# A change to a kernel

A Trainium2 kernel in Tile. Each change is traced through the code before it is run; then its result is given, and at the end why.

## The inputs

From the reference program:

~~~python
D_MODEL = 1024
BATCH = 1
SEQ = 1024
DEPTH = 1
MEM_LEN = 256
HD = 64
SB_HEADS = 8
FOX_HEADS = 8
MEM_HEADS = 4
MEM_HD = 128
D_SB = SB_HEADS * HD
D_FOX = FOX_HEADS * HD
D_MEM = MEM_HEADS * MEM_HD
N_BRANCH = 3
D_FF = 4 * D_MODEL
BLOCK_Q = 128
EPS = 1e-6
NEG_INF = -1e30
SPLITS = (D_SB, D_SB, D_SB, D_FOX, D_FOX, D_FOX, FOX_HEADS, D_MEM, N_BRANCH * D_MODEL)
D_IN = sum(SPLITS)
kernel_name = "hybrid_stickbreak_fox_memory_block"
_drawn_inputs = setup_inputs
def setup_inputs(seed: int = 0) -> dict:
    key = jax.random.key(seed)
    ks = jax.random.split(key, 20)
    def w(k, shape, fan_in):
        return jax.random.normal(k, shape, jnp.float32) * fan_in ** -0.5
    def gain(k, shape):
        return 1.0 + 0.02 * jax.random.normal(k, shape, jnp.float32)
    L = DEPTH
    return {
        "x": jax.random.normal(ks[0], (BATCH, SEQ, D_MODEL), jnp.float32),
        "mem": jax.random.normal(ks[1], (BATCH, MEM_LEN, D_MODEL), jnp.float32),
        "g_mix_norm": gain(ks[2], (L, D_MODEL)),
        "g_mem_norm": gain(ks[3], (L, D_MODEL)),
        "w_in": w(ks[4], (L, D_MODEL, D_IN), D_MODEL),
        "b_forget": 3.0 + 0.5 * jax.random.normal(ks[5], (L, FOX_HEADS), jnp.float32),
        "g_fox_q": gain(ks[6], (L, HD)),
        "g_fox_k": gain(ks[7], (L, HD)),
        "g_mem_q": gain(ks[8], (L, MEM_HD)),
        "g_mem_k": gain(ks[9], (L, MEM_HD)),
        "w_mem_kv": w(ks[10], (L, D_MODEL, 2 * D_MEM), D_MODEL),
        "w_branch_sb": w(ks[11], (L, D_SB, D_MODEL), D_SB),
        "w_branch_fox": w(ks[12], (L, D_FOX, D_MODEL), D_FOX),
        "w_branch_mem": w(ks[13], (L, D_MEM, D_MODEL), D_MEM),
        "w_out": w(ks[14], (L, D_MODEL, D_MODEL), D_MODEL),
        "g_mlp_norm": gain(ks[15], (L, D_MODEL)),
        "w_ff_up": w(ks[16], (L, D_MODEL, D_FF), D_MODEL),
        "w_ff_down": w(ks[17], (L, D_FF, D_MODEL), D_FF),
    }
def setup_inputs(seed=0):
    import zlib
    import numpy as np
    out = dict(_drawn_inputs(seed))
    spreads = {}
    factors = {'g_mix_norm': 5.439,
     'g_mem_norm': 8.0,
     'g_fox_q': 8.0,
     'g_fox_k': 8.0,
     'g_mem_q': 8.0,
     'g_mem_k': 8.0,
     'g_mlp_norm': 9.261}
    for name, (base, spread) in spreads.items():
        noise = np.random.default_rng([zlib.crc32(name.encode()), seed]).standard_normal(out[name].shape)
        drawn = base * np.exp(spread * noise) if base else spread * noise
        out[name] = __import__('jax').numpy.asarray(drawn.astype(out[name].dtype))
    for name, factor in factors.items():
        out[name] = (out[name] * factor).astype(out[name].dtype)
    return out
~~~

## The kernel

This version passes the check below. Parts that the changes do not touch are left out, as marked.

~~~python
from contextlib import ExitStack
import numpy as np
import concourse.bacc as _bacc
import concourse.bass as bass
import concourse.tile as tile
from concourse import mybir
from concourse.bass_utils import run_bass_kernel_spmd as _run
from concourse.masks import make_identity
from concourse._compat import with_exitstack
F32 = mybir.dt.float32
F32R = mybir.dt.float32r
I32 = mybir.dt.int32
AF = mybir.ActivationFunctionType
ALU = mybir.AluOpType
AX = mybir.AxisListType
P = 128
S = 1024
D = 1024
KD = D // P
ST = S // P
MEM = 256
HD = 64
DFF = 4096
EPS = 1e-6
NEG = -1e30
WS = 4 * 264
C_SBQ, C_SBK, C_SBV = 0, 512, 1024
C_FXQ, C_FXK, C_FXV = 1536, 2048, 2560
C_F, C_MQ, C_G = 3072, 3080, 3592
def f32(ap):
    return ap.bitcast(F32)
# ... lines 32 to 52 left out
):
    nc = tc.nc
    uid = [0]
    def nm(s):
        uid[0] += 1
        return f"{s}{uid[0]}"
    class Pool:
        def __init__(self, name, side=None, **tags):
            self.tags = tags
            self.cm = tc.tile_pool(name=name, bufs=1, reuse_waits="tile",
                                   **({"side": side} if side else {}))
            self.p = self.cm.__enter__()
        def t(self, tag, shape, dt=F32):
            return self.p.tile(shape, dt, tag=tag, name=nm(tag), bufs=self.tags[tag])
        def close(self):
            self.cm.__exit__(None, None, None)
    C = Pool("c", st=24, st16=8, ss=4)
    dram = ctx.enter_context(tc.tile_pool(name="dram", bufs=1, space=bass.MemoryType.DRAM))
    psum = ctx.enter_context(tc.tile_pool(name="ps", bufs=1, space=bass.MemoryType.PSUM))
    PSB = {"pp": 2, "sc": 3, "tr": 2, "pv": 1}
    def bank(tag):
        return psum.tile([P, 512], F32, tag=tag, name=nm(tag), bufs=PSB[tag])
    flip = [0]
    ROT = ("pp", "sc", "sc", "pp", "sc")
    def mmbank():
        flip[0] += 1
        return bank(ROT[flip[0] % 5])
    ident = C.p.tile([P, P], F32, tag="ident", name="ident")
    make_identity(nc, ident)
    tri = C.p.tile([P, P], F32, tag="tri", name="tri")
    nc.gpsimd.memset(tri, 0.0)
    nc.gpsimd.affine_select(out=tri, in_=tri, pattern=[[-1, P]], compare_op=ALU.is_ge,
                            fill=NEG, base=0, channel_multiplier=1)
    sm = C.p.tile([P, 8], F32, tag="sm", name="sm")
    zero, one = sm[:, 0:1], sm[:, 1:2]
    nc.vector.memset(zero, 0.0)
    nc.vector.memset(one, 1.0)
    gq2, gk2, gmq, gmk, bfg = (sm[:, i:i + 1] for i in range(2, 7))
    for h in range(2):
        nc.sync.dma_start(gq2[h * HD:(h + 1) * HD], g_fq)
        nc.sync.dma_start(gk2[h * HD:(h + 1) * HD], g_fk)
    nc.sync.dma_start(gmq, g_mq)
    nc.sync.dma_start(gmk, g_mk)
    nc.sync.dma_start(bfg[:8], b_forget)
    nc.vector.tensor_scalar(gq2, gq2, HD ** -0.5, None, ALU.mult)
    nc.vector.tensor_scalar(gmq, gmq, P ** -0.5, None, ALU.mult)
    o_scr = [dram.tile([512, S], F32, name=f"o_scr{b}", tag=f"o_scr{b}") for b in range(3)]
    gate_scr = dram.tile([3 * D, S], F32, name="gate_scr", tag="gate_scr")
    fq_scr = dram.tile([8, 4, S], F32, name="fq_scr", tag="fq_scr")
    fk_scr = dram.tile([8, 4, S], F32, name="fk_scr", tag="fk_scr")
    def stat(n, dt=F32):
        return (C.t("st", [P, 2], dt) if n <= 2 else C.t("st16", [P, 16], dt))[:, :n]
    def rsqrt(ss, n, inv):
        v = stat(n)
        nc.vector.tensor_scalar(v, ss, inv, EPS, ALU.mult, ALU.add)
        y0 = stat(n, I32)
        nc.vector.tensor_scalar(y0, v.bitcast(I32), -0.5, 1597463007.0, ALU.mult, ALU.add)
        y = y0.bitcast(F32)
        for _ in range(3):
            a = stat(n)
            nc.vector.scalar_tensor_tensor(a, y, -0.5, y, ALU.mult, ALU.mult)
            nc.vector.tensor_tensor(a, a, v, ALU.mult)
            y2 = stat(n)
            nc.vector.scalar_tensor_tensor(y2, a, 1.5, y, ALU.add, ALU.mult)
            y = y2
        return y
    def load_w(pieces, kk, n, pool=None):
        pool = pool or W
        raw = W.t("raw", [P, WS])[:, :kk * n].rearrange("p (k n) -> p k n", n=n)
        for off, src in pieces:
            m = src.shape[1]
            nc.sync.dma_start(raw[:, :, off:off + m], src.rearrange("(k p) n -> p k n", p=P))
        hi = pool.t("whi", [P, WS], F32R)[:, :kk * n].rearrange("p (k n) -> p k n", n=n)
        lo = pool.t("wlo", [P, WS], F32R)[:, :kk * n].rearrange("p (k n) -> p k n", n=n)
        nc.scalar.activation(hi, raw, AF.Copy)
        nc.vector.tensor_tensor(lo, raw, f32(hi), ALU.subtract)
        return hi, lo
    def mm3(ps, pairs):
        n = len(pairs)
        for i, ((lh, ll), (rh, rl)) in enumerate(pairs):
            nc.tensor.matmul(ps, lh, rh, start=(i == 0), stop=False)
            nc.tensor.matmul(ps, lh, rl, start=False, stop=False)
            nc.tensor.matmul(ps, ll, rh, start=False, stop=(i == n - 1))
    def normed_T(xt, gb, hi, lo, c0, scratch):
        ss = stat(1)
        xs = scratch()
        nc.scalar.activation(xs, xt, AF.Square, accum_out=ss)
        r = rsqrt(ss, 1, 1.0 / D)
        nc.vector.scalar_tensor_tensor(xs, xt, r, gb, ALU.mult, ALU.mult)
        for k4 in range(2):
            tr = bank("tr")
            for j in range(4):
                k = 4 * k4 + j
                nc.tensor.transpose(tr[:, j * P:(j + 1) * P], xs[:, k * P:(k + 1) * P], ident)
            tr4 = tr.rearrange("p (k s) -> p k s", s=P)
            h_ = hi[:, 4 * k4:4 * k4 + 4, c0:c0 + P]
            nc.scalar.activation(h_, tr4, AF.Copy)
            nc.vector.tensor_tensor(lo[:, 4 * k4:4 * k4 + 4, c0:c0 + P], tr4, f32(h_), ALU.subtract)
    def g_broadcast(pool, tag, g):
        gb = pool.t(tag, [P, D])
        nc.sync.dma_start(gb, g.partition_broadcast(P))
        return gb
    H = Pool("h", side="right", hi=1, lo=1)
    W = Pool("w", raw=2, whi=3, wlo=3)
    A = Pool("a", v=2, pth=3, ptl=2, e=3, r=2, o=3)
    N = Pool("n0", gb=2, xt=3, xs=3)
    hTh = H.t("hi", [P, KD, S], F32R)
    hTl = H.t("lo", [P, KD, S], F32R)
    vt = A.t("v", [P, 4096], F32R)
    mhh = vt[:, :2048].rearrange("p (k s) -> p k s", k=KD)
    mhl = vt[:, 2048:].rearrange("p (k s) -> p k s", k=KD)
    gb = g_broadcast(N, "gb", g_memn)
    for m in range(2):
        mt = N.t("xt", [P, D])
        nc.sync.dma_start(mt, mem[m * P:(m + 1) * P, :])
        normed_T(mt, gb, mhh, mhl, m * P, lambda: N.t("xs", [P, D]))
    gb = g_broadcast(N, "gb", g_mix)
    for s in range(ST):
        xt = N.t("xt", [P, D])
        nc.sync.dma_start(xt, x[s * P:(s + 1) * P, :])
        normed_T(xt, gb, hTh, hTl, s * P, lambda: N.t("xs", [P, D]))
    N.close()
    B = Pool("b", q=4, q2=4, k1=6, k2=6)
    vt = A.t("v", [P, 4096], F32R)
    mkh = vt[:, 0:1024].rearrange("p (h m) -> p h m", h=4)
    mkl = vt[:, 1024:2048].rearrange("p (h m) -> p h m", h=4)
    mvh = vt[:, 2048:3072].rearrange("p (j e) -> p j e", j=2)
    mvl = vt[:, 3072:4096].rearrange("p (j e) -> p j e", j=2)
    def head_stats(ps, ss, hd):
        sq = A.t("o", [P, 512])[:, :256]
        nc.scalar.activation(sq, ps, AF.Square)
        nc.vector.tensor_reduce(ss, sq.rearrange("p (h d) -> p h d", d=hd), AX.X, ALU.add)
    def natural(w2, hh, hl, s, n=256):
        ps = bank("pp")[:, :n]
        mm3(ps, [((hh[:, k, s * P:(s + 1) * P], hl[:, k, s * P:(s + 1) * P]),
                  (w2[k // 4][0][:, k % 4, :], w2[k // 4][1][:, k % 4, :])) for k in range(KD)])
        return ps
    def halves(w, cols):
        res = []
        for h in range(2):
            rows = slice(h * 512, (h + 1) * 512)
            pieces, off = [], 0
            for c0, n in cols:
                pieces.append((off, w[rows, c0:c0 + n]))
                off += n
            res.append(load_w(pieces, 4, off))
        return res
    for c in range(2):
        w2 = halves(w_kv, [(c * 256, 256)])
        raw = A.t("e", [P, D])[:, :512].rearrange("p (m d) -> p m d", m=2)
        ss = stat(4)
        for m in range(2):
            ps = natural(w2, mhh, mhl, m)
            nc.vector.tensor_copy(raw[:, m, :], ps)
            head_stats(ps, ss[:, 2 * m:2 * m + 2], P)
        r = rsqrt(ss, 4, 1.0 / P)
        raw4 = raw.rearrange("p m (h d) -> p (m h) d", h=2)
        nc.vector.tensor_tensor(raw4, raw4, r.unsqueeze(2).to_broadcast([P, 4, P]), ALU.mult)
        tr = bank("tr")
        for h in range(2):
            for m in range(2):
                nc.tensor.transpose(tr[:, (2 * h + m) * P:(2 * h + m + 1) * P],
                                    raw[:, m, h * P:(h + 1) * P], ident)
        dh = vt[:, 512 * c:512 * c + 512]
        dl = vt[:, 1024 + 512 * c:1024 + 512 * c + 512]
        nc.scalar.activation(dh, tr, AF.Copy, scale=gmk)
        nc.vector.scalar_tensor_tensor(dl, tr, gmk, f32(dh), ALU.mult, ALU.subtract)
    for c in range(2):
        w2 = halves(w_kv, [(512 + c * 256, 256)])
        for m in range(2):
            ps = natural(w2, mhh, mhl, m)
            dh = mvh[:, m, c * 256:(c + 1) * 256]
            nc.scalar.activation(dh, ps, AF.Copy)
            nc.vector.tensor_tensor(mvl[:, m, c * 256:(c + 1) * 256], ps, f32(dh), ALU.subtract)
    def mem_attention(h, half, qh, ql):
        pt_ = A.t("e", [P, D])
        pr = pt_.rearrange("p (t m) -> p t m", m=MEM)
        l = stat(4)
        for t2 in range(2):
            sc = bank("sc")
            for j in range(2):
                t = 2 * t2 + j
                mm3(sc[:, j * MEM:(j + 1) * MEM],
                    [((qh[:, t * P:(t + 1) * P], ql[:, t * P:(t + 1) * P]), (mkh[:, h, :], mkl[:, h, :]))])
            mx = stat(2)
            nc.vector.tensor_reduce(mx, sc.rearrange("p (t m) -> p t m", m=MEM), AX.X, ALU.max)
            nc.vector.tensor_scalar(mx, mx, -1.0, None, ALU.mult)
            for j in range(2):
                t = 2 * t2 + j
                nc.scalar.activation(pr[:, t, :], sc[:, j * MEM:(j + 1) * MEM], AF.Exp,
                                     bias=mx[:, j:j + 1], accum_out=l[:, t:t + 1])
        rl = stat(4)
        nc.vector.reciprocal(rl, l)
        for t in range(4):
            nc.vector.tensor_scalar(pr[:, t, :], pr[:, t, :], rl[:, t:t + 1], None, ALU.mult)
        pv = bank("pv")
        pairs = []
        for j in range(2):
            tr = bank("tr")
            for t in range(4):
                nc.tensor.transpose(tr[:, t * P:(t + 1) * P], pr[:, t, j * P:(j + 1) * P], ident)
            ph = A.t("pth", [P, 512], F32R)
            pl = A.t("ptl", [P, 512], F32R)
            nc.scalar.activation(ph, tr, AF.Copy)
            nc.vector.tensor_tensor(pl, tr, f32(ph), ALU.subtract)
            pairs.append(((mvh[:, j, h * P:(h + 1) * P], mvl[:, j, h * P:(h + 1) * P]), (ph, pl)))
        mm3(pv, pairs)
        ot = A.t("o", [P, 512])
        nc.scalar.activation(ot, pv, AF.Copy)
        nc.sync.dma_start(o_scr[2][h * P:(h + 1) * P, half * 512:(half + 1) * 512], ot)
    def mem_queries():
        for c in range(2):
            w2 = halves(w_in, [(C_MQ + c * 256, 256)])
            for half in range(2):
                raw = A.t("r", [P, D]).rearrange("p (t d) -> p t d", t=4)
                ss = stat(8)
                for t in range(4):
                    ps = natural(w2, hTh, hTl, 4 * half + t)
                    nc.vector.tensor_copy(raw[:, t, :], ps)
                    head_stats(ps, ss[:, 2 * t:2 * t + 2], P)
                r = rsqrt(ss, 8, 1.0 / P)
                raw8 = raw.rearrange("p t (h d) -> p (t h) d", h=2)
                nc.vector.tensor_tensor(raw8, raw8, r.unsqueeze(2).to_broadcast([P, 8, P]), ALU.mult)
                qs = []
                for h in range(2):
                    tr = bank("tr")
                    for t in range(4):
                        nc.tensor.transpose(tr[:, t * P:(t + 1) * P], raw[:, t, h * P:(h + 1) * P], ident)
                    qh = B.t("q", [P, 512], F32R)
                    ql = B.t("q2", [P, 512], F32R)
                    nc.scalar.activation(qh, tr, AF.Copy, scale=gmq)
                    nc.vector.scalar_tensor_tensor(ql, tr, gmq, f32(qh), ALU.mult, ALU.subtract)
                    qs.append((2 * c + h, half, qh, ql))
                yield qs
    def transposed(w, hh, hl, half):
        ps = bank("pp")
        mm3(ps, [((w[0][:, k, :], w[1][:, k, :]),
                  (hh[:, k, half * 512:half * 512 + 512], hl[:, k, half * 512:half * 512 + 512]))
                 for k in range(KD)])
        return ps
    def values(c0, extra=None):
        vt = A.t("v", [P, 4096], F32R).rearrange("p (s h d) -> p s h d", s=ST, h=4)
        w2 = halves(w_in, [(c0, 256 + (8 if extra is not None else 0))])
        for s in range(ST):
            ps = natural(w2, hTh, hTl, s, 264 if extra is not None else 256)
            p4 = ps[:, :256].rearrange("p (h d) -> p h d", h=4)
            nc.scalar.activation(vt[:, s, :, 0:HD], p4, AF.Copy)
            nc.vector.tensor_tensor(vt[:, s, :, HD:P], p4, f32(vt[:, s, :, 0:HD]), ALU.subtract)
            if extra is not None:
                nc.vector.tensor_copy(extra[:, s * 8:(s + 1) * 8], ps[:, 256:264])
            yield vt
    def causal_pv(h4, vt, g, es, ob, oc):
        pv = bank("pv")[:, :256]
        js = list(range(2 * g + 1, -1, -1))
        for b in range(g + 1):
            tr = bank("tr")
            ph = A.t("pth", [P, 512], F32R)
            pl = A.t("ptl", [P, 512], F32R)
            lo_c = 0
            for jj in range(2):
                j = js[2 * b + jj]
                for a in range(2):
                    if j > 2 * g + a:
                        nc.gpsimd.memset(f32(ph[:, 0:P]), 0.0)
                        nc.gpsimd.memset(f32(pl[:, 0:P]), 0.0)
                        lo_c = P
                        continue
                    nc.tensor.transpose(tr[:, jj * 256 + a * P:jj * 256 + (a + 1) * P],
                                        es[a][:, j * P:(j + 1) * P], ident)
            nc.scalar.activation(ph[:, lo_c:], tr[:, lo_c:], AF.Copy)
            nc.vector.tensor_tensor(pl[:, lo_c:], tr[:, lo_c:], f32(ph[:, lo_c:]), ALU.subtract)
            for jj in range(2):
                j = js[2 * b + jj]
                for i, p in enumerate((ph, pl)):
                    nc.tensor.matmul(pv, vt[:, j, h4, :], p[:, jj * 256:(jj + 1) * 256],
                                     start=(b == 0 and jj == 0 and i == 0),
                                     stop=(b == g and jj == 1 and i == 1))
        o = ob[:HD, oc:oc + 256]
        nc.scalar.activation(o, pv[HD:P, :], AF.Copy)
        nc.vector.tensor_tensor(o, o, pv[0:HD, :], ALU.add)
    def chunks(i):
        res, n = [], P * (i + 1)
        for c in range(0, n, 512):
            m = min(512, n - c)
            res.append((c, max(m, 256), m))
        return res
# ... lines 339 to 348 left out
                nc.tensor.matmul(sc, q, h["k1"][ci][:, :m], start=True, stop=False)
                nc.tensor.matmul(sc, q, h["k2"][ci][:, :m], start=False, stop=True)
# ... lines 351 to 361 left out
    def fox_scores(h, g):
        es = []
        for a in range(2):
# ... lines 365 to 367 left out
            q = h["q"][i // 4][:, (i % 4) * P:(i % 4 + 1) * P]
            q2 = h["q2"][i // 4][:68, (i % 4) * P:(i % 4 + 1) * P]
            ch = chunks(i)
            mx, l, scs = stat(2), stat(2), []
            for ci, (c, m, u) in enumerate(ch):
                sc = bank("sc")[:, :m]
                nc.tensor.matmul(sc, q, h["k1"][ci][:, :m], start=True, stop=False)
                nc.tensor.matmul(sc, q2, h["k2"][ci][:68, :m], start=False, stop=True)
                if c + u == n:
                    dg = sc[:, u - P:u]
                    nc.vector.tensor_tensor(dg, dg, tri, ALU.add)
                nc.vector.tensor_reduce(mx[:, ci:ci + 1], sc[:, :u], AX.X, ALU.max)
                scs.append(sc)
            nx = stat(1)
            if len(ch) == 2:
                nc.vector.tensor_tensor(nx, mx[:, 0:1], mx[:, 1:2], ALU.max)
                nc.vector.tensor_scalar(nx, nx, -1.0, None, ALU.mult)
            else:
                nc.vector.tensor_scalar(nx, mx[:, 0:1], -1.0, None, ALU.mult)
            for ci, (c, m, u) in enumerate(ch):
                nc.scalar.activation(e[:, c:c + u], scs[ci][:, :u], AF.Exp, bias=nx,
                                     accum_out=l[:, ci:ci + 1])
# ... lines 390 to 398 left out
    def new_heads(keys):
        return [{k: [None, None] for k in keys} for _ in range(2)]
    def sb_proj(p, heads):
        w = load_w([(0, w_in[:, C_SBQ + p * P:C_SBQ + (p + 1) * P])], 8, P)
        for half in range(2):
            ps = transposed(w, hTh, hTl, half)
            for b in range(2):
                q = heads[b]["q"][half] = B.t("q", [P, 512], F32R)
                src = ps[b * HD:(b + 1) * HD, :]
                nc.scalar.activation(q[:HD], src, AF.Copy)
                nc.vector.tensor_tensor(q[HD:], src, f32(q[:HD]), ALU.subtract)
        yield
        w = load_w([(0, w_in[:, C_SBK + p * P:C_SBK + (p + 1) * P])], 8, P)
        for half in range(2):
            ps = transposed(w, hTh, hTl, half)
            for b in range(2):
                k1 = heads[b]["k1"][half] = B.t("k1", [P, 512], F32R)
                k2 = heads[b]["k2"][half] = B.t("k2", [P, 512], F32R)
                src = ps[b * HD:(b + 1) * HD, :]
                nc.scalar.activation(k1[:HD], src, AF.Copy)
                nc.scalar.activation(k1[HD:], src, AF.Copy)
                nc.vector.tensor_tensor(k2[:HD], src, f32(k1[:HD]), ALU.subtract)
                nc.vector.tensor_tensor(k2[HD:], src, f32(k1[:HD]), ALU.subtract)
        yield
    def fox_proj(p, heads):
        w2 = halves(w_in, [(C_FXQ + p * P, P), (C_FXK + p * P, P)])
        for half in range(2):
            raw = A.t("r", [P, D]).rearrange("p (t d) -> p t d", t=4)
            ss = C.t("ss", [P, 16])
            for t in range(4):
                ps = natural(w2, hTh, hTl, 4 * half + t)
                nc.scalar.activation(raw[:, t, :], ps, AF.Copy)
                head_stats(ps, ss[:, 4 * t:4 * t + 4], HD)
                if t < 3:
                    yield
            r = rsqrt(ss, 16, 1.0 / HD)
            raw16 = raw.rearrange("p t (h d) -> p (t h) d", h=4)
            nc.vector.tensor_tensor(raw16, raw16, r.unsqueeze(2).to_broadcast([P, 16, HD]), ALU.mult)
            trs = []
            for qk in range(2):
                tr = bank("tr")
                for t in range(4):
                    nc.tensor.transpose(tr[:, t * P:(t + 1) * P], raw[:, t, qk * P:(qk + 1) * P], ident)
                g_ = (gq2, gk2)[qk]
                for b in range(2):
                    hs = slice(b * HD, (b + 1) * HD)
                    cols = slice(half * 512, half * 512 + 512)
                    src = tr[hs, :]
                    if qk == 0:
                        q = heads[b]["q"][half] = B.t("q", [P, 512], F32R)
                        q2 = heads[b]["q2"][half] = B.t("q2", [P, 512], F32R)
                        nc.sync.dma_start(f32(q2[HD:HD + 4, :]), fq_scr[2 * p + b, :, cols])
                        nc.scalar.activation(q[:HD], src, AF.Copy, scale=g_[hs])
                        nc.scalar.activation(q2[:HD], src, AF.Copy, scale=g_[hs])
                        nc.vector.scalar_tensor_tensor(q[HD:], src, g_[hs], f32(q[:HD]),
                                                       ALU.mult, ALU.subtract)
                    else:
                        k1 = heads[b]["k1"][half] = B.t("k1", [P, 512], F32R)
                        k2 = heads[b]["k2"][half] = B.t("k2", [P, 512], F32R)
                        nc.sync.dma_start(f32(k2[HD:HD + 4, :]), fk_scr[2 * p + b, :, cols])
                        nc.scalar.activation(k1[:HD], src, AF.Copy, scale=g_[hs])
                        nc.scalar.activation(k1[HD:], src, AF.Copy, scale=g_[hs])
                        nc.vector.scalar_tensor_tensor(k2[:HD], src, g_[hs], f32(k1[:HD]),
                                                       ALU.mult, ALU.subtract)
            yield
    def gates(b, func):
        for n in range(b * KD, (b + 1) * KD):
            w = load_w([(0, w_in[:, C_G + n * P:C_G + (n + 1) * P])], 8, P)
            for half in range(2):
                ps = transposed(w, hTh, hTl, half)
                gt = A.t("o", [P, 512])
                nc.scalar.activation(gt, ps, func)
                nc.sync.dma_start(gate_scr[n * P:(n + 1) * P, half * 512:(half + 1) * 512], gt)
            yield
    def forget_rows(fn):
        y = A.t("r", [P, D])[:8]
        for half in range(2):
            ps = bank("pp")
            for t in range(4):
                s = 4 * half + t
                nc.tensor.transpose(ps[:8, t * P:(t + 1) * P], fn[:, s * 8:(s + 1) * 8], ident)
            nc.vector.tensor_scalar(y[:, half * 512:half * 512 + 512], ps[:8, :], bfg[:8], None, ALU.add)
        e = A.t("r", [P, D])[:8]
        nc.vector.scalar_tensor_tensor(e, y, -1.0, y, ALU.mult, ALU.min)
        nc.scalar.activation(e, e, AF.Exp)
        nc.scalar.activation(e, e, AF.Ln, bias=one[:8])
        nc.vector.scalar_tensor_tensor(y, y, 0.0, e, ALU.min, ALU.subtract)
        nc.vector.tensor_tensor_scan(out=y, data0=y, data1=zero[:8].to_broadcast([8, S]), initial=0.0,
                                     op0=ALU.add, op1=ALU.add)
        for half in range(2):
            cols = slice(half * 512, half * 512 + 512)
            yh = y[:, cols]
            for sgn, dst, r0, o0 in ((1.0, fq_scr, 0, 2), (-1.0, fk_scr, 2, 0)):
                fh = A.t("pth", [P, 512], F32R)[:8]
                fl = A.t("ptl", [P, 512], F32R)[:8]
                nc.scalar.activation(fh, yh, AF.Copy, scale=sgn)
                nc.vector.scalar_tensor_tensor(fl, yh, sgn, f32(fh), ALU.mult, ALU.subtract)
                nc.sync.dma_start(dst[:, r0, cols], f32(fh))
                nc.sync.dma_start(dst[:, r0 + 1, cols], f32(fl))
                on = A.t("pth", [P, 512], F32R)[:8]
                nc.gpsimd.memset(f32(on), 1.0)
                nc.sync.dma_start(dst[:, o0, cols], f32(on))
                nc.sync.dma_start(dst[:, o0 + 1, cols], f32(on))
    class Fill:
        def __init__(self):
            self.q = []
        def add(self, gen, n):
            self.q.append([gen, n])
        def left(self):
            return sum(n for _, n in self.q)
        def step(self, n):
            while n > 0 and self.q:
                try:
                    next(self.q[0][0])
                    self.q[0][1] -= 1
                    n -= 1
                except StopIteration:
                    self.q.pop(0)
        def drain(self):
            while self.q:
                self.step(1)
    def attend(scores, heads, vt, hbase, scr, fills):
        seq = [(b, g) for b in range(2) for g in range(4)]
        es = scores(heads[0], 0)
        ob = None
        for n, (b, g) in enumerate(seq):
            nxt = scores(heads[seq[n + 1][0]], seq[n + 1][1]) if n + 1 < len(seq) else None
            fills(n)
            if g % 2 == 0:
                ob = A.t("o", [P, 512])
            causal_pv((hbase + b) % 4, vt, g, es, ob, (g % 2) * 256)
            if g % 2 == 1:
                r0 = (hbase + b) * HD
                nc.sync.dma_start(scr[r0:r0 + HD, (g // 2) * 512:(g // 2) * 512 + 512], ob[:HD, :])
            es = nxt
    def run(gen):
        last = None
        for last in gen:
            pass
        return last
    holder = {}
    def values_to(key, c0, extra=None):
        for vt in values(c0, extra):
            holder[key] = vt
            yield
    fox_order = (2, 3, 0, 1)
    fn = C.p.tile([P, 64], F32, tag="fn", name="fn")
    heads = new_heads(("q", "k1", "k2"))
    prev = []
    for qs in mem_queries():
# ... lines 549 to 552 left out
    for q_ in prev:
        mem_attention(*q_)
    run(values_to("sb0", C_SBV))
    gate_fill = Fill()
    gate_fill.add(gates(2, AF.Sigmoid), 8)
    gate_fill.add(gates(0, AF.Sigmoid), 8)
    for p in range(4):
        nh = new_heads(("q", "q2", "k1", "k2"))
        late = Fill()
        if p < 3:
            late.add(sb_proj(p + 1, nh), 2)
        else:
            late.add(fox_proj(fox_order[0], nh), 8)
        def fills(n, p=p, late=late):
            if n % 2 == 0:
                gate_fill.step(1)
            if p == 1 and n == 5:
                run(values_to("sb1", C_SBV + 256))
            if p == 3 and n == 1:
                run(values_to("fx1", C_FXV + 256, fn))
                forget_rows(fn)
            if n >= 4:
                late.step((n % 2) if p < 3 else 2)
        attend(sb_scores, heads, holder["sb0" if p < 2 else "sb1"], 2 * p, o_scr[0], fills)
        late.drain()
        heads = nh
    gate_fill.drain()
    order = ((2, 2), (0, 0), (1, 1))
    def branch(bi, gpool, gtag, ttag):
        b, sc_ = order[bi]
        os_ = [None] * 4
        ks = (2, 3, 0, 1)
        for k in ks:
            raw = W.t("raw", [P, WS])[:, :S]
            nc.sync.dma_start(raw, o_scr[sc_][k * P:(k + 1) * P, :])
            oh, ol = O.t("oh", [P, S], F32R), O.t("ol", [P, S], F32R)
            nc.scalar.activation(oh, raw, AF.Copy)
            nc.vector.tensor_tensor(ol, raw, f32(oh), ALU.subtract)
            os_[k] = (oh, ol)
        for d2 in range(4):
            w = load_w([(0, w_br[b][:, d2 * 256:(d2 + 1) * 256])], 4, 256)
            for dd in range(2):
                d = 2 * d2 + dd
                gt = gpool.t(gtag, [P, S])
                nc.sync.dma_start(gt, gate_scr[b * D + d * P:b * D + (d + 1) * P, :])
                if b == 1:
                    nc.scalar.activation(gt, gt, AF.Sigmoid)
                for half in range(2):
                    cols = slice(half * 512, half * 512 + 512)
                    ps = bank("pp") if bi < 2 else mmbank()
                    mm3(ps, [((w[0][:, k, dd * P:(dd + 1) * P], w[1][:, k, dd * P:(dd + 1) * P]),
                              (os_[k][0][:, cols], os_[k][1][:, cols])) for k in ks])
                    a_ = acc[d][:, cols]
                    if bi == 0:
                        nc.vector.tensor_tensor(a_, ps, gt[:, cols], ALU.mult)
                        continue
                    tm = gpool.t(ttag, [P, 512])
                    nc.vector.tensor_tensor(tm, ps, gt[:, cols], ALU.mult)
                    nc.vector.tensor_tensor(a_, a_, tm, ALU.add)
                    if bi == 2:
                        nc.scalar.activation(mh[:, d, cols], a_, AF.Copy)
                        nc.vector.tensor_tensor(ml[:, d, cols], a_, f32(mh[:, d, cols]), ALU.subtract)
            yield
    gate_fill.add(gates(1, AF.Copy), 8)
    for n_, p in enumerate(fox_order):
        nh = new_heads(("q", "q2", "k1", "k2"))
        late = Fill()
        if n_ < 3:
            late.add(fox_proj(fox_order[n_ + 1], nh), 8)
        else:
            gate_fill.drain()
            H.close()
            X = Pool("x", side="right", x=8)
            O = Pool("o", side="right", oh=4, ol=4)
            acc = [X.t("x", [P, S]) for _ in range(KD)]
            late.add(branch(0, A, "r", "o"), 4)
            late.add(branch(1, A, "r", "o"), 4)
        def fills(n, n_=n_, late=late):
            if n_ == 0 and n == 1:
                run(values_to("fx0", C_FXV))
            if n_ < 3:
                if n in (0, 2, 3):
                    gate_fill.step(1)
                if n >= 4:
                    late.step(2)
            else:
                late.step(1)
        attend(fox_scores, heads, holder["fx0" if p < 2 else "fx1"], 2 * p, o_scr[1], fills)
        late.drain()
        heads = nh
    B.close()
    A.close()
    M = Pool("m", h=1, l=1)
    G = Pool("g", gt=3, tmp=2)
    mh = M.t("h", [P, KD, S], F32R)
    ml = M.t("l", [P, KD, S], F32R)
    run(branch(2, G, "gt", "tmp"))
    G.close()
    O.close()
    H2 = Pool("h2", side="right", hi=1, lo=1)
    N = Pool("n", gb=1, xs=1)
    h2h, h2l = H2.t("hi", [P, KD, S], F32R), H2.t("lo", [P, KD, S], F32R)
    gb = g_broadcast(N, "gb", g_mlp)
    xm = []
    for s in range(ST):
        t = X.t("x", [P, D])
        nc.sync.dma_start(t, x[s * P:(s + 1) * P, :])
        xm.append(t)
    for c in range(4):
        w2 = halves(w_out, [(c * 256, 256)])
        for s in range(ST):
            ps = mmbank()[:, :256]
            ts_ = slice(s * P, (s + 1) * P)
            mm3(ps, [((mh[:, k, ts_], ml[:, k, ts_]),
                      (w2[k // 4][0][:, k % 4, :], w2[k // 4][1][:, k % 4, :])) for k in range(KD)])
            a_ = xm[s][:, c * 256:(c + 1) * 256]
            nc.vector.tensor_tensor(a_, a_, ps, ALU.add)
            if c == 3:
                normed_T(xm[s], gb, h2h, h2l, s * P, lambda: N.t("xs", [P, D]))
    N.close()
    M.close()
    U = Pool("u", uh=6, ul=6, t=4, whi=2, wlo=2)
    NF = DFF // P
    us = [None] * NF
    def up(f):
        w = load_w([(0, w_up[:, f * P:(f + 1) * P])], 8, P)
        uh, ul = U.t("uh", [P, S], F32R), U.t("ul", [P, S], F32R)
        for half in range(2):
            cols = slice(half * 512, half * 512 + 512)
            ps = mmbank()
            mm3(ps, [((w[0][:, k, :], w[1][:, k, :]), (h2h[:, k, cols], h2l[:, k, cols]))
# ... lines 684 to 691 left out
        cs = slice(ch * 512, ch * 512 + 512)
        w2 = [load_w([(0, w_down[(4 * fc + 2 * j) * P:(4 * fc + 2 * j + 2) * P, cs])], 2, 512, U)
              for j in range(2)]
# ... lines 695 to 703 left out
    NC_ = NF // 4
# ... lines 705 to 722 left out
def kernel(x, mem, g_mix_norm, g_mem_norm, w_in, b_forget, g_fox_q, g_fox_k, g_mem_q, g_mem_k,
# ... lines 724 to 733 left out
    aps = {k: nc.dram_tensor(k, v.shape, F32, kind="ExternalInput").ap() for k, v in arrays.items()}
    out = nc.dram_tensor("out_0_dram", (S, D), F32, kind="ExternalOutput").ap()
# ... lines 736 to 744 left out
~~~

## The check

Each version is built for the chip and then run in the instruction-level simulator with its race detector on. The run must end, and the outputs must be finite and agree with the reference within bounds. A version can fail by a data race, a semaphore race, a deadlock, NaN or inf, wrong values, a read of memory that it has not written, or a refusal by the build. The simulator fills memory that was never written with NaN and refuses most reads of bytes that still belong to an earlier tile. Tile gives a tile its slot at its first write; tiles of one tag take their slots in the order in which the code first writes them, while other ready work may be reordered; a deadlock over slots is found when the kernel is built. The race detector takes semaphore waits and drains, with what follows from them, as order. Queue order serves between TensorE's matmuls and transposes, except in the row-tile case below; on another engine it does not order a compute instruction's write after an earlier compute instruction's read, whatever the distance. It also counts as data races, when nothing orders them, two engines on one PSUM bank and 32-partition quadrant, reads included; two matmuls from different row tiles of one tiling mode into one bank and quadrant; and two Pool instructions in which different Q7 cores both read or both write the same 16 partitions, the cores being counted from each operand's start partition. A wait on an engine's compute instruction covers its earlier compute instructions. Most reads of SBUF or PSUM bytes last written under another tensor's name are refused, padding included.

## Change 1, to the kernel above

~~~diff
--- before.py
+++ after.py
@@ -88,14 +88,6 @@
     nc.vector.memset(zero, 0.0)
     nc.vector.memset(one, 1.0)
     gq2, gk2, gmq, gmk, bfg = (sm[:, i:i + 1] for i in range(2, 7))
-    for h in range(2):
-        nc.sync.dma_start(gq2[h * HD:(h + 1) * HD], g_fq)
-        nc.sync.dma_start(gk2[h * HD:(h + 1) * HD], g_fk)
-    nc.sync.dma_start(gmq, g_mq)
-    nc.sync.dma_start(gmk, g_mk)
-    nc.sync.dma_start(bfg[:8], b_forget)
-    nc.vector.tensor_scalar(gq2, gq2, HD ** -0.5, None, ALU.mult)
-    nc.vector.tensor_scalar(gmq, gmq, P ** -0.5, None, ALU.mult)
     o_scr = [dram.tile([512, S], F32, name=f"o_scr{b}", tag=f"o_scr{b}") for b in range(3)]
     gate_scr = dram.tile([3 * D, S], F32, name="gate_scr", tag="gate_scr")
     fq_scr = dram.tile([8, 4, S], F32, name="fq_scr", tag="fq_scr")
@@ -133,58 +125,86 @@
             nc.tensor.matmul(ps, lh, rh, start=(i == 0), stop=False)
             nc.tensor.matmul(ps, lh, rl, start=False, stop=False)
             nc.tensor.matmul(ps, ll, rh, start=False, stop=(i == n - 1))
-    def normed_T(xt, gb, hi, lo, c0, scratch):
+    def sum_squares(xt, junk):
         ss = stat(1)
-        xs = scratch()
-        nc.scalar.activation(xs, xt, AF.Square, accum_out=ss)
+        nc.scalar.activation(junk, xt, AF.Square, accum_out=ss)
+        return ss
+    def normed_T(xt, g2, hi, lo, c0, pool, ss, by_pool=False):
+        if by_pool:
+            xg = pool.t("xg", [P, D])
+            for k4 in range(2):
+                cs = slice(k4 * 512, k4 * 512 + 512)
+                nc.gpsimd.tensor_tensor(xg[:, cs], xt[:, cs], g2[k4], ALU.mult)
         r = rsqrt(ss, 1, 1.0 / D)
-        nc.vector.scalar_tensor_tensor(xs, xt, r, gb, ALU.mult, ALU.mult)
+        xh = []
+        for k4 in range(2):
+            cs = slice(k4 * 512, k4 * 512 + 512)
+            xs = pool.t("xs", [P, 512])
+            if by_pool:
+                nc.vector.tensor_scalar(xs, xg[:, cs], r, None, ALU.mult)
+            else:
+                nc.vector.scalar_tensor_tensor(xs, xt[:, cs], r, g2[k4], ALU.mult, ALU.mult)
+            xh.append(xs)
         for k4 in range(2):
             tr = bank("tr")
             for j in range(4):
-                k = 4 * k4 + j
-                nc.tensor.transpose(tr[:, j * P:(j + 1) * P], xs[:, k * P:(k + 1) * P], ident)
+                nc.tensor.transpose(tr[:, j * P:(j + 1) * P], xh[k4][:, j * P:(j + 1) * P], ident)
             tr4 = tr.rearrange("p (k s) -> p k s", s=P)
             h_ = hi[:, 4 * k4:4 * k4 + 4, c0:c0 + P]
             nc.scalar.activation(h_, tr4, AF.Copy)
             nc.vector.tensor_tensor(lo[:, 4 * k4:4 * k4 + 4, c0:c0 + P], tr4, f32(h_), ALU.subtract)
-    def g_broadcast(pool, tag, g):
-        gb = pool.t(tag, [P, D])
-        nc.sync.dma_start(gb, g.partition_broadcast(P))
-        return gb
+    def g_broadcast(pool, g):
+        row = pool.t("row", [1, D + P])
+        nc.vector.memset(row[:, D:], 1.0)
+        nc.sync.dma_start(row[:, :D], g)
+        res = []
+        for half in range(2):
+            b = bank("sc")
+            nc.tensor.matmul(b, row[:, D:], row[:, half * 512:half * 512 + 512], start=True, stop=True)
+            res.append(b)
+        return res
     H = Pool("h", side="right", hi=1, lo=1)
     W = Pool("w", raw=2, whi=3, wlo=3)
-    A = Pool("a", v=2, pth=3, ptl=2, e=3, r=2, o=3)
-    N = Pool("n0", gb=2, xt=3, xs=3)
+    A = Pool("a", v=2, pth=2, ptl=2, e=3, r=2, o=3, ob=1)
+    N = Pool("n0", gb=1, xt=3, xj=1, xs=3, xg=2, row=1)
     hTh = H.t("hi", [P, KD, S], F32R)
     hTl = H.t("lo", [P, KD, S], F32R)
     vt = A.t("v", [P, 4096], F32R)
     mhh = vt[:, :2048].rearrange("p (k s) -> p k s", k=KD)
     mhl = vt[:, 2048:].rearrange("p (k s) -> p k s", k=KD)
-    gb = g_broadcast(N, "gb", g_memn)
+    mts = []
     for m in range(2):
         mt = N.t("xt", [P, D])
         nc.sync.dma_start(mt, mem[m * P:(m + 1) * P, :])
-        normed_T(mt, gb, mhh, mhl, m * P, lambda: N.t("xs", [P, D]))
-    gb = g_broadcast(N, "gb", g_mix)
-    for s in range(ST):
-        xt = N.t("xt", [P, D])
-        nc.sync.dma_start(xt, x[s * P:(s + 1) * P, :])
-        normed_T(xt, gb, hTh, hTl, s * P, lambda: N.t("xs", [P, D]))
-    N.close()
-    B = Pool("b", q=4, q2=4, k1=6, k2=6)
+        mts.append(mt)
+    gbm = g_broadcast(N, g_memn)
+    for m in range(2):
+        normed_T(mts[m], gbm, mhh, mhl, m * P, N, sum_squares(mts[m], N.t("xg", [P, D])))
+    gbx = N.t("gb", [P, D])
+    for half, b in enumerate(g_broadcast(N, g_mix)):
+        nc.scalar.activation(gbx[:, half * 512:half * 512 + 512], b, AF.Copy)
+    gbx = [gbx[:, :512], gbx[:, 512:]]
+    def norm_x(s0, s1):
+        for s in range(s0, s1):
+            xt = N.t("xt", [P, D])
+            nc.sync.dma_start(xt, x[s * P:(s + 1) * P, :])
+            ss = sum_squares(xt, N.t("xj", [P, D]))
+            normed_T(xt, gbx, hTh, hTl, s * P, N, ss, True)
     vt = A.t("v", [P, 4096], F32R)
     mkh = vt[:, 0:1024].rearrange("p (h m) -> p h m", h=4)
     mkl = vt[:, 1024:2048].rearrange("p (h m) -> p h m", h=4)
     mvh = vt[:, 2048:3072].rearrange("p (j e) -> p j e", j=2)
     mvl = vt[:, 3072:4096].rearrange("p (j e) -> p j e", j=2)
     def head_stats(ps, ss, hd):
-        sq = A.t("o", [P, 512])[:, :256]
+        sq = A.t("o", [P, 512])
         nc.scalar.activation(sq, ps, AF.Square)
         nc.vector.tensor_reduce(ss, sq.rearrange("p (h d) -> p h d", d=hd), AX.X, ALU.add)
-    def natural(w2, hh, hl, s, n=256):
-        ps = bank("pp")[:, :n]
-        mm3(ps, [((hh[:, k, s * P:(s + 1) * P], hl[:, k, s * P:(s + 1) * P]),
+    def natural(w2, hh, hl, s, n=256, cnt=2):
+        ps = bank("pp")[:, :cnt * n]
+        for i in range(cnt):
+            ts_ = slice((s + i) * P, (s + i + 1) * P)
+            mm3(ps[:, i * n:(i + 1) * n],
+                [((hh[:, k, ts_], hl[:, k, ts_]),
                   (w2[k // 4][0][:, k % 4, :], w2[k // 4][1][:, k % 4, :])) for k in range(KD)])
         return ps
     def halves(w, cols):
@@ -199,12 +219,12 @@
         return res
     for c in range(2):
         w2 = halves(w_kv, [(c * 256, 256)])
+        norm_x(2 * c, 2 * c + 2)
         raw = A.t("e", [P, D])[:, :512].rearrange("p (m d) -> p m d", m=2)
         ss = stat(4)
-        for m in range(2):
-            ps = natural(w2, mhh, mhl, m)
-            nc.vector.tensor_copy(raw[:, m, :], ps)
-            head_stats(ps, ss[:, 2 * m:2 * m + 2], P)
+        ps = natural(w2, mhh, mhl, 0)
+        nc.vector.tensor_copy(raw, ps.rearrange("p (m d) -> p m d", m=2))
+        head_stats(ps, ss, P)
         r = rsqrt(ss, 4, 1.0 / P)
         raw4 = raw.rearrange("p m (h d) -> p (m h) d", h=2)
         nc.vector.tensor_tensor(raw4, raw4, r.unsqueeze(2).to_broadcast([P, 4, P]), ALU.mult)
@@ -219,11 +239,21 @@
         nc.vector.scalar_tensor_tensor(dl, tr, gmk, f32(dh), ALU.mult, ALU.subtract)
     for c in range(2):
         w2 = halves(w_kv, [(512 + c * 256, 256)])
-        for m in range(2):
-            ps = natural(w2, mhh, mhl, m)
-            dh = mvh[:, m, c * 256:(c + 1) * 256]
-            nc.scalar.activation(dh, ps, AF.Copy)
-            nc.vector.tensor_tensor(mvl[:, m, c * 256:(c + 1) * 256], ps, f32(dh), ALU.subtract)
+        norm_x(4 + 2 * c, 6 + 2 * c)
+        ps = natural(w2, mhh, mhl, 0).rearrange("p (m d) -> p m d", m=2)
+        dh = mvh[:, :, c * 256:(c + 1) * 256]
+        nc.scalar.activation(dh, ps, AF.Copy)
+        nc.vector.tensor_tensor(mvl[:, :, c * 256:(c + 1) * 256], ps, f32(dh), ALU.subtract)
+    for h in range(2):
+        nc.sync.dma_start(gq2[h * HD:(h + 1) * HD], g_fq)
+        nc.sync.dma_start(gk2[h * HD:(h + 1) * HD], g_fk)
+    nc.sync.dma_start(gmq, g_mq)
+    nc.sync.dma_start(gmk, g_mk)
+    nc.sync.dma_start(bfg[:8], b_forget)
+    nc.vector.tensor_scalar(gq2, gq2, HD ** -0.5, None, ALU.mult)
+    nc.vector.tensor_scalar(gmq, gmq, P ** -0.5, None, ALU.mult)
+    N.close()
+    B = Pool("b", q=4, q2=4, k1=6, k2=6)
     def mem_attention(h, half, qh, ql):
         pt_ = A.t("e", [P, D])
         pr = pt_.rearrange("p (t m) -> p t m", m=MEM)
@@ -266,10 +296,10 @@
             for half in range(2):
                 raw = A.t("r", [P, D]).rearrange("p (t d) -> p t d", t=4)
                 ss = stat(8)
-                for t in range(4):
+                for t in range(0, 4, 2):
                     ps = natural(w2, hTh, hTl, 4 * half + t)
-                    nc.vector.tensor_copy(raw[:, t, :], ps)
-                    head_stats(ps, ss[:, 2 * t:2 * t + 2], P)
+                    nc.vector.tensor_copy(raw[:, t:t + 2, :], ps.rearrange("p (t d) -> p t d", t=2))
+                    head_stats(ps, ss[:, 2 * t:2 * t + 4], P)
                 r = rsqrt(ss, 8, 1.0 / P)
                 raw8 = raw.rearrange("p t (h d) -> p (t h) d", h=2)
                 nc.vector.tensor_tensor(raw8, raw8, r.unsqueeze(2).to_broadcast([P, 8, P]), ALU.mult)
@@ -293,11 +323,13 @@
     def values(c0, extra=None):
         vt = A.t("v", [P, 4096], F32R).rearrange("p (s h d) -> p s h d", s=ST, h=4)
         w2 = halves(w_in, [(c0, 256 + (8 if extra is not None else 0))])
-        for s in range(ST):
-            ps = natural(w2, hTh, hTl, s, 264 if extra is not None else 256)
-            p4 = ps[:, :256].rearrange("p (h d) -> p h d", h=4)
-            nc.scalar.activation(vt[:, s, :, 0:HD], p4, AF.Copy)
-            nc.vector.tensor_tensor(vt[:, s, :, HD:P], p4, f32(vt[:, s, :, 0:HD]), ALU.subtract)
+        cnt = 1 if extra is not None else 2
+        for s in range(0, ST, cnt):
+            ps = natural(w2, hTh, hTl, s, 264 if extra is not None else 256, cnt)
+            p4 = ps[:, :256 * cnt].rearrange("p (s h d) -> p s h d", s=cnt, h=4)
+            vs = vt[:, s:s + cnt]
+            nc.scalar.activation(vs[:, :, :, 0:HD], p4, AF.Copy)
+            nc.vector.tensor_tensor(vs[:, :, :, HD:P], p4, f32(vs[:, :, :, 0:HD]), ALU.subtract)
             if extra is not None:
                 nc.vector.tensor_copy(extra[:, s * 8:(s + 1) * 8], ps[:, 256:264])
             yield vt
@@ -425,11 +457,11 @@
         for half in range(2):
             raw = A.t("r", [P, D]).rearrange("p (t d) -> p t d", t=4)
             ss = C.t("ss", [P, 16])
-            for t in range(4):
+            for t in range(0, 4, 2):
                 ps = natural(w2, hTh, hTl, 4 * half + t)
-                nc.scalar.activation(raw[:, t, :], ps, AF.Copy)
-                head_stats(ps, ss[:, 4 * t:4 * t + 4], HD)
-                if t < 3:
+                nc.scalar.activation(raw[:, t:t + 2, :], ps.rearrange("p (t d) -> p t d", t=2), AF.Copy)
+                head_stats(ps, ss[:, 4 * t:4 * t + 8], HD)
+                if t < 2:
                     yield
             r = rsqrt(ss, 16, 1.0 / HD)
             raw16 = raw.rearrange("p t (h d) -> p (t h) d", h=4)
@@ -525,7 +557,7 @@
             nxt = scores(heads[seq[n + 1][0]], seq[n + 1][1]) if n + 1 < len(seq) else None
             fills(n)
             if g % 2 == 0:
-                ob = A.t("o", [P, 512])
+                ob = A.t("ob", [P, 512])
             causal_pv((hbase + b) % 4, vt, g, es, ob, (g % 2) * 256)
             if g % 2 == 1:
                 r0 = (hbase + b) * HD
@@ -562,7 +594,7 @@
         if p < 3:
             late.add(sb_proj(p + 1, nh), 2)
         else:
-            late.add(fox_proj(fox_order[0], nh), 8)
+            late.add(fox_proj(fox_order[0], nh), 4)
         def fills(n, p=p, late=late):
             if n % 2 == 0:
                 gate_fill.step(1)
@@ -572,7 +604,7 @@
                 run(values_to("fx1", C_FXV + 256, fn))
                 forget_rows(fn)
             if n >= 4:
-                late.step((n % 2) if p < 3 else 2)
+                late.step((n % 2) if p < 3 else 1)
         attend(sb_scores, heads, holder["sb0" if p < 2 else "sb1"], 2 * p, o_scr[0], fills)
         late.drain()
         heads = nh
@@ -618,7 +650,7 @@
         nh = new_heads(("q", "q2", "k1", "k2"))
         late = Fill()
         if n_ < 3:
-            late.add(fox_proj(fox_order[n_ + 1], nh), 8)
+            late.add(fox_proj(fox_order[n_ + 1], nh), 4)
         else:
             gate_fill.drain()
             H.close()
@@ -634,7 +666,7 @@
                 if n in (0, 2, 3):
                     gate_fill.step(1)
                 if n >= 4:
-                    late.step(2)
+                    late.step(1)
             else:
                 late.step(1)
         attend(fox_scores, heads, holder["fx0" if p < 2 else "fx1"], 2 * p, o_scr[1], fills)
@@ -650,9 +682,12 @@
     G.close()
     O.close()
     H2 = Pool("h2", side="right", hi=1, lo=1)
-    N = Pool("n", gb=1, xs=1)
+    N = Pool("n", gb=1, xs=2)
+    sq8 = N.p.tile([P, 32], F32, tag="sq8", name="sq8")
     h2h, h2l = H2.t("hi", [P, KD, S], F32R), H2.t("lo", [P, KD, S], F32R)
-    gb = g_broadcast(N, "gb", g_mlp)
+    gb = N.t("gb", [P, D])
+    nc.sync.dma_start(gb, g_mlp.partition_broadcast(P))
+    gb = [gb[:, :512], gb[:, 512:]]
     xm = []
     for s in range(ST):
         t = X.t("x", [P, D])
@@ -667,8 +702,11 @@
                       (w2[k // 4][0][:, k % 4, :], w2[k // 4][1][:, k % 4, :])) for k in range(KD)])
             a_ = xm[s][:, c * 256:(c + 1) * 256]
             nc.vector.tensor_tensor(a_, a_, ps, ALU.add)
+            nc.scalar.activation(ps, a_, AF.Square, accum_out=sq8[:, 4 * s + c:4 * s + c + 1])
             if c == 3:
-                normed_T(xm[s], gb, h2h, h2l, s * P, lambda: N.t("xs", [P, D]))
+                ss = stat(1)
+                nc.vector.tensor_reduce(ss, sq8[:, 4 * s:4 * s + 4], AX.X, ALU.add)
+                normed_T(xm[s], gb, h2h, h2l, s * P, N, ss)
     N.close()
     M.close()
     U = Pool("u", uh=6, ul=6, t=4, whi=2, wlo=2)
~~~

### Trace

1. The hunks, in order.
 - (a) The DMAs into `gq2`, `gk2`, `gmq`, `gmk`, `bfg`, and the two scalings, leave the head of the kernel.
 - (b) `sum_squares` is split out. `normed_T` works on 512-wide `xs` halves, with an optional Pool product in `xg`. `g_broadcast` becomes a K=1 matmul from `row` into two `sc` banks. Tags change: `pth` 3 to 2, new `ob`, and pool `n0`. `norm_x` is added.
 - (c) `natural` puts two row blocks in one `pp` bank, and `head_stats` takes 512 columns.
 - (d) The kv loops call `norm_x`. After both loops come the moved DMAs, then `N.close()` and pool `b`.
 - (e) `mem_queries`, `values` and `fox_proj` take pairs, and the Fill counts go from 8 to 4.
 - (f) `ob` gets its own tag.
 - (g) The last norm uses `sq8`, and ScalarE squares into `ps`.

2. Hunk (a): who writes each column of `sm` before its first read? `zero` is column 0 and `one` is column 1, both still memset at the head. `gq2`, `gk2`, `gmq`, `gmk`, `bfg` are columns 2 to 6, and their only writers are now the block after the second kv loop. First reads: `gq2`/`gk2` in `fox_proj`, `gmq` in `mem_queries`, `bfg` in `forget_rows`; all three are traced later than that block. `gmk` remains.

3. `gmk` is column 5. The first kv loop, at c=0, ends with `nc.scalar.activation(dh, tr, AF.Copy, scale=gmk)` and `nc.vector.scalar_tensor_tensor(dl, tr, gmk, f32(dh), ALU.mult, ALU.subtract)`. The line `nc.sync.dma_start(gmk, g_mk)` stands below that loop and below the second one (`halves(w_kv, [(512 + c * 256, 256)])`). In program order there are two reads on ScalarE and two on VectorE (c=0 and c=1), then the write.

4. Could scheduling bring the DMA ahead of those reads? Dependencies follow the order in which the code traces accesses. A read followed by a write of the same bytes is a write-after-read, so the DMA waits for the activation. Could another name have filled the bytes? `sm` has a single slot of its own in pool `c`, and only columns 0 and 1 are written before this. The slot is assigned by `memset(zero)`, so nothing is refused for lack of a slot; column 5 is simply unwritten in all 128 partitions. The scale operand is therefore never-written memory, NaN in the simulator, on every schedule. The values would go into `mkh` and `mkl` and so into every memory score. This is a finding: a read of unwritten memory.

5. Does anything in hunk (b) stop the build first? Space in pool `n0`, per partition: gb 4096, xt 12288, xj 4096, xs 6144, xg 8192, row 4608, total 39424 bytes. Pool `b`, which takes the same place after it, needs 16 × 2048 + 4 × 2048 = 40960, more than `n0`. Pool `a` loses 2048 from `pth` and gains 2048 with `ob`, so it stays at 69632. With H 65536, W 33792, `b` 40960 and `c` about 2848 the sum is 212768, and the limit is about 212,800. It fits, as it did before.

6. Operands of (b). The memory norm reads `g2[k4]` from PSUM as in1 of a VectorE instruction whose in0 `xt` is SBUF: one PSUM tensor input, which the Trainium skill's "PSUM — Partial Sum Buffer" page allows. The Pool multiply reads `xt` and `gbx`, both in SBUF, because ScalarE copied the banks to `gb` first. The matmul takes a [1,128] and a [1,512] operand at partition 0 and fills one bank; both parts of `row` are written before it, the ones by `memset(row[:, D:], 1.0)`. Whether `g` already has a shape matching `row[:, :D]` is decided in lines left out.

7. Slots of (b). `sc` has 3 banks: memory gains take 1 and 2; mix gains take 3 and then one that is free again, such as 1 after its last memory `scalar_tensor_tensor` (m=1, k4=0), traced earlier. `row` has one slot, and its second writer waits for the first pair of matmuls. `xt`: two memory tiles, then x tile 0, then tile 1 after the memory norm of m=0. `xg`: two junk tiles, then products in turn. `xs`: three slots for two live halves. Every release depends on earlier instructions only; no cycle.

8. Hunks (c) and (d). In `natural`, i=0 finishes its 24 matmuls before i=1 starts with `start=True` in the same bank. The same page says first_mm clears bits and not data, and group 0 is complete, so its columns 0 to 255 survive. Shapes: `raw` [P,2,256] from 512 columns; `ss` holds 4 values ordered (m h), which is the order of `raw4`. `norm_x` covers 0–2, 2–4, 4–6, 6–8, so all of `hTh` is written before `mem_queries`.

9. Hunk (e). `values` with `extra` keeps cnt=1 and n=264; without it, s=0,2,4,6 fill 512 columns. `fox_proj` yields after t=0 and at the end of each half: 4 in all, matching the Fill count. In `head_stats`, `ss[:, 4*t:4*t+8]` is 8 sums of 64 columns, ending at 16 for t=2.

10. Hunks (f) and (g). `ob` with one slot: the next allocation waits for the DMA of the previous one, which is already issued. `pth`=2 is enough for the two `ph` held in `mem_attention`. At the end, M 65536 + X 32768 + H2 65536 + W 33792 + N 8320 + C 2848 = 208800, under the limit. The square into `ps` is fp32 and is traced after VectorE's read of that bank, so Tile orders it; columns 4s to 4s+3 of `sq8` are written for c=0..3 before the reduce.

11. Weighing: the `gmk` reads in the first kv loop are certain on every schedule, and no earlier refusal shows in the printed lines. NaN downstream would be a consequence of that read. The forecast is a failure through a read of memory never written, with E as the nearest alternative label.

Verdict before the run: it reads memory that it has not written, or goes out of bounds (chance of passing: 3 in 100).

### Result

The version read memory that it had not written, or went out of bounds.

~~~text
RuntimeError: Attempt to read data for sbuf tensor sm_73 (id: 8) accessed memory that's uninitialized
~~~

## Trying a fix

Steps 2 and 3 found it: the message names `sm_73`, the tile `sm`, whose column 5 is `gmk`. Only that column is read in the first kv loop, so its load alone must stand above it; the other four keep their new place.

~~~diff
--- before.py
+++ after.py
@@ -218,4 +218,5 @@
             res.append(load_w(pieces, 4, off))
         return res
+    nc.sync.dma_start(gmk, g_mk)
     for c in range(2):
         w2 = halves(w_kv, [(c * 256, 256)])
@@ -249,5 +250,4 @@
         nc.sync.dma_start(gk2[h * HD:(h + 1) * HD], g_fk)
     nc.sync.dma_start(gmq, g_mq)
-    nc.sync.dma_start(gmk, g_mk)
     nc.sync.dma_start(bfg[:8], b_forget)
     nc.vector.tensor_scalar(gq2, gq2, HD ** -0.5, None, ALU.mult)
~~~

The load is now traced before the `scale=gmk` activation and the VectorE read, so both wait for it and find all 128 partitions written. No tile, slot or byte is added, and the failing version already got through the build. What remains is a fault that the stop hid: a race or a wrong value in the paired `natural`, in `ob` or in `sq8`. The trace found none there, so a pass is likely. Chance of passing: 88 in 100.

The patched version passed the check.

The pass confirms the fault and shows no second one behind it in the whole run; the patched version was not run on a chip. The patch cures: the reads now depend on the load. It gives up only the late place of this one small DMA, which again stands ahead of the x loads in the code. The loads of the other four columns and the two scalings stay where the change put them. The printed code shows no other place to mend.

## Why change 1 failed

The deciding rule is that a version can fail by a read of memory that it has not written; it comes from the check's statement. Tile takes dependencies in traced order, so a load traced below its readers becomes a write after them and cannot supply them. Before the change all loads of `sm` stood at the head, which made each of them a write that the later reads wait for. A chip would be harmed: the memory keys would be scaled by whatever the SBUF bytes held, not by `g_mk` (not run).

The trace in hindsight. The forecast was right, and by the real cause. Steps 3 and 4 decided it. One detail of step 2 is false, without effect on the verdict: `gq2` and `gmq` are first read by the scalings in the moved block, after their DMAs, and not in `fox_proj` and `mem_queries`. The recounts agree: `n0` 39424, `b` 40960, `a` 69632, the main sum 212768 against about 212,800, and the tail 208800.

Step 6 left the shape of `g` open because its lines are left out. The simulator raised the error, so the build had finished; that settles that the build takes this shape, the space sums and the absence of a slot cycle in step 7. The first run stopped before any output could be compared: the `gmk` reads need the result of the first paired `natural`, so that pair had run, but its values were not checked, and the square into `ps` of step 10 was not reached. The patched version passed with both in place, so their order and values hold under the check.

To carry over. When a block of small loads is moved later in a Tile kernel, list each loaded column and find its first read in traced order. One early reader, here the `scale=gmk` in the first kv loop, makes the moved load a write after the read.
